# A change to a kernel

A Trainium2 kernel in Tile for eight cores. Each change is traced through the code before it is run; then its result is given, and at the end why.

## The inputs

From the reference program:

~~~python
D_MODEL = 2048
BATCH = 1
SEQ = 512
DEPTH = 1
D_MIX = D_MODEL
CHUNK = 128
SGU_GROUPS = 8
SGU_DIM = (D_MIX // 2) // SGU_GROUPS
SGU_WIDTH = SGU_GROUPS * SGU_DIM
HEAD_DIM = 64
N_Q_HEADS = (D_MIX // 2) // HEAD_DIM
N_KV_HEADS = 2
WINDOW = 128
ATTN_WIDTH = N_Q_HEADS * HEAD_DIM
KV_WIDTH = N_KV_HEADS * HEAD_DIM
IN_WIDTH = 2 * SGU_WIDTH + ATTN_WIDTH + 2 * KV_WIDTH
PEER_HEADS = 8
N_KEYS = 128
N_EXPERTS = N_KEYS * N_KEYS
PEER_TOPK = 16
D_QUERY = 256
EXPERT_BLOCK = 128
EPS = 1e-6
kernel_name = "hybrid_gmlp_swa_sink_peer_block"
_first_inputs = setup_float32
_narrow_inputs = setup_float32
_drawn_inputs = setup_float32
def setup_float32(seed: int = 0) -> dict:
    key = jax.random.key(0)
    ks = jax.random.split(key, 16)
    L = DEPTH
    def nrm(k, shape, scale):
        return jax.random.normal(k, shape, jnp.float32) * scale
    return {
        "x": nrm(ks[0], (BATCH, SEQ, D_MODEL), 1.0),
        "norm1_g": 1.0 + nrm(ks[1], (L, D_MODEL), 0.01),
        "w_in": nrm(ks[2], (L, D_MODEL, IN_WIDTH), D_MODEL ** -0.5),
        "sgu_ln_g": 1.0 + nrm(ks[3], (L, SGU_GROUPS, SGU_DIM), 0.01),
        "sgu_ln_b": nrm(ks[4], (L, SGU_GROUPS, SGU_DIM), 0.01),
        "w_spatial": nrm(ks[5], (L, SGU_GROUPS, CHUNK, CHUNK), CHUNK ** -0.5),
        "b_spatial": 1.0 + nrm(ks[6], (L, SGU_GROUPS, CHUNK), 0.01),
        "attn_sinks": nrm(ks[7], (L, N_Q_HEADS), 0.5),
        "w_out": nrm(ks[8], (L, D_MIX, D_MODEL), D_MIX ** -0.5),
        "norm2_g": 1.0 + nrm(ks[9], (L, D_MODEL), 0.01),
        "w_query": nrm(ks[10], (L, D_MODEL, PEER_HEADS * D_QUERY), D_MODEL ** -0.5),
        "sub_keys": nrm(ks[11], (L, 2, N_KEYS, D_QUERY // 2), (D_QUERY // 2) ** -0.5),
        "expert_down": nrm(ks[12], (L, N_EXPERTS, D_MODEL), D_MODEL ** -0.5),
        "expert_up": nrm(ks[13], (L, N_EXPERTS, D_MODEL), PEER_HEADS ** -0.5),
        "norm_f_g": 1.0 + nrm(ks[14], (D_MODEL,), 0.01),
    }
def setup_float32(seed=0):
    import zlib
    import numpy as np
    out = dict(_first_inputs(seed))
    spreads = {}
    factors = {}
    for name, (base, spread) in spreads.items():
        noise = np.random.default_rng([zlib.crc32(name.encode()), seed]).standard_normal(out[name].shape)
        drawn = base * np.exp(spread * noise) if base else spread * noise
        out[name] = __import__('jax').numpy.asarray(drawn.astype(out[name].dtype))
    for name, factor in factors.items():
        out[name] = (out[name] * factor).astype(out[name].dtype)
    return out
def setup_float32(seed=0):
    out = dict(_narrow_inputs(seed))
    wider = {'norm1_g': 4.32,
     'sgu_ln_g': 7.29,
     'sgu_ln_b': 7.58,
     'b_spatial': 5.83,
     'attn_sinks': 11.51,
     'norm2_g': 3.79,
     'norm_f_g': 6.27}
    for name, times in wider.items():
        mean = out[name].mean()
        out[name] = (mean + times * (out[name] - mean)).astype(out[name].dtype)
    return out
def setup_float32(seed=0):
    import zlib
    import numpy as np
    out = dict(_drawn_inputs(seed))
    spreads = {}
    factors = {}
    for name, (base, spread) in spreads.items():
        noise = np.random.default_rng([zlib.crc32(name.encode()), seed]).standard_normal(out[name].shape)
        drawn = base * np.exp(spread * noise) if base else spread * noise
        out[name] = __import__('jax').numpy.asarray(drawn.astype(out[name].dtype))
    for name, factor in factors.items():
        out[name] = (out[name] * factor).astype(out[name].dtype)
    return out
def setup_inputs():
    return {k: jnp.asarray(v).astype(jnp.bfloat16) for k, v in setup_float32(0).items()}
~~~

## The kernel

This version passes the check below. Parts that the changes do not touch are left out, as marked.

~~~python
from contextlib import ExitStack
import concourse.bass as bass
import concourse.tile as tile
from concourse import mybir
BF = mybir.dt.bfloat16
F32 = mybir.dt.float32
U32 = mybir.dt.uint32
ALU = mybir.AluOpType
ACTF = mybir.ActivationFunctionType
AX = mybir.AxisListType
ALL = ("core_a", "core_b", "hbm")
GROUPS = [list(range(8))]
EPS = 1e-6
NEG = -1e30
MARK = -3e38
def input_shard_spec():
    return {
        "sgu_ln_g": (None, ALL, None),
        "sgu_ln_b": (None, ALL, None),
        "w_spatial": (None, ALL, None, None),
        "b_spatial": (None, ALL, None),
        "attn_sinks": (None, ALL),
# ... lines 23 to 28 left out
def kernel(tc, ins, outs):
# ... lines 30 to 39 left out
    with es:
# ... lines 41 to 43 left out
        P = es.enter_context(tc.sbuf_pool(name="persist", bufs=1))
        PS = es.enter_context(tc.psum_pool(name="ps", bufs=1))
        def pg(shape=(128, 512), dt=F32, name="pg"):
            return PS.tile(list(shape), dt, name=name, tag="g", bufs=4)
        def pt(shape=(128, 1024), dt=BF, name="pt"):
            return PS.tile(list(shape), dt, name=name, tag="t", bufs=2)
        def pd(shape=(128, 1024), dt=BF, name="pd"):
            return PS.tile(list(shape), dt, name=name, tag="d", bufs=2)
        ident = P.tile([128, 128], BF, name="ident")
        blk1 = P.tile([128, 128], BF, name="blk1")
        half = P.tile([128, 1], F32, name="half")
        dT = [P.tile([128, 16, 128], BF, name=f"dT{i}") for i in range(16)]
        h2T = P.tile([128, 2, 8, 2, 256], BF, name="h2T")
        x2 = P.tile([128, 4, 256], BF, name="x2")
        gf = P.tile([128, 256], BF, name="gf")
        skT = P.tile([128, 2, 128], BF, name="skT")
        qTr = P.tile([128, 2, 512], BF, name="qTr")
        rbc2 = P.tile([128, 512], BF, name="rbc2")
        xt = P.tile([128, 4, 256], BF, name="xt")
        xr = P.tile([128, 2, 512], BF, name="xr")
        p1 = ExitStack()
        A = p1.enter_context(tc.sbuf_pool(name="p1", bufs=1))
        gsm = A.tile([16, 128], BF, name="gsm")
        wsp = A.tile([128, 128], BF, name="wsp")
        g2s = A.tile([1, 256], BF, name="g2s")
        bsp = A.tile([1, 128], BF, name="bsp")
        snk = A.tile([128, 2], BF, name="snk")
        lng = A.tile([128, 2, 128], BF, name="lng")
        sk = A.tile([128, 2, 128], BF, name="sk")
        wo = A.tile([128, 16, 256], BF, name="wo")
        xo = A.tile([128, 4, 256], BF, name="xo")
        wq = A.tile([128, 16, 256], BF, name="wq")
        dns = []
        def load_dn():
            i = len(dns)
            if 3 <= i < 5:
                dn = dflat[i + 11]
            else:
                dn = P.tile([128, 2048], BF, name="dn", tag="dn", bufs=3)[:]
            src = down_d[128 * i:128 * (i + 1), :]
            for e in range(4):
                nc.sync.dma_start(out=dn[:, 512 * e:512 * (e + 1)],
                                  in_=src[32 * e:32 * (e + 1)].rearrange("a (g c) -> g a c", g=4))
            dns.append(dn)
        def dpv(i):
            v = dns[i].bitcast(U32).rearrange("p (e b k) -> p k e b", e=4, k=8)
            nc.vector.transpose(dflat[i].bitcast(U32).rearrange("p (k e a) -> p k e a", k=8, e=4), v)
        def dpw(i, k):
            return dflat[i].rearrange("p (k e two) -> p k e two", k=8, two=2)[:, k // 2, :, k % 2]
        onef = A.tile([128, 128], F32, name="onef")
        oneb = A.tile([128, 128], BF, name="oneb")
        identf = A.tile([128, 128], F32, name="identf")
        mask = A.tile([128, 2, 256], BF, name="mask")
        kz = [A.tile([128, 512], BF, name=f"kz{h}") for h in range(2)]
        io_p = A.tile([128, 128], mybir.dt.int32, name="io_p")
        io_f = A.tile([128, 128], F32, name="io_f")
        g1T = A.tile([128, 16], F32, name="g1T")
        ss = A.tile([128, 4], F32, name="ss")
        rstd = A.tile([128, 4], F32, name="rstd")
        dg = A.tile([128, 4, 128], BF, name="dg")
        rbc1 = A.tile([128, 512], F32, name="rbc1")
        g2T = A.tile([128, 2], F32, name="g2T")
        wspT = A.tile([128, 128], BF, name="wspT")
        snf = A.tile([128, 2], F32, name="snf")
        vk = A.tile([128, 4, 192], BF, name="vk")
        vg = A.tile([128, 4, 128], BF, name="vg")
        qT = A.tile([128, 512], BF, name="qT")
        ut = A.tile([128, 512], BF, name="ut")
        uT = A.tile([128, 512], BF, name="uT")
        mx = A.tile([128, 2, 2, 2], F32, name="mx")
        nmx = A.tile([128, 2, 2, 2], F32, name="nmx")
        esk = A.tile([128, 2, 2, 2], F32, name="esk")
        den = A.tile([128, 2, 2, 2], F32, name="den")
        bst = A.tile([128, 4, 6], F32, name="bst")
        mv = A.tile([128, 4, 2], F32, name="mv")
        rs = A.tile([128, 4], F32, name="rs")
        vn = A.tile([128, 4, 128], BF, name="vn")
        aT = A.tile([128, 512], BF, name="aT")
        at = A.tile([128, 512], BF, name="at")
        gT = A.tile([128, 1], F32, name="gT")
        Cb = A.tile([128, 128], F32, name="Cb")
        rstd8 = A.tile([128, 4], F32, name="rstd8")
        nrstd8 = A.tile([128, 4], F32, name="nrstd8")
        p0 = ExitStack()
        A0 = p0.enter_context(tc.sbuf_pool(name="p0", bufs=1))
        dflat = [t[:].rearrange("p k e -> p (k e)") for t in dT]
# ... lines 130 to 132 left out
        xT = A0.tile([128, 16, 512], BF, name="xT")
        w_v = w_in.rearrange("(k p) c -> p k c", p=128)
        nc.scalar.dma_start(out=gsm[:], in_=ins["norm1_g"][0].rearrange("(k p) -> k p", p=128))
        def load_x(T):
            nc.sync.dma_start(out=xs[T], in_=x[128 * T:128 * (T + 1), :])
        def load_w(c, part):
            ks = slice(4 * c, 4 * c + 4)
            for o, n, src in (((256, 128, pid * 128 + 2048), (384, 64, (pid // 4) * 64 + 3072), (448, 64, (pid // 4) * 64 + 3200)),
                              ((0, 128, pid * 128), (128, 128, pid * 128 + 1024)))[part]:
                nc.sync.dma_start(out=wi[c][:, :, o:o + n], in_=w_v[:, ks, bass.ds(src, n)])
# ... lines 143 to 160 left out
        zero = A.tile([128, 512], BF, name="zero")
# ... lines 162 to 186 left out
        gfl = ins["norm_f_g"].rearrange("(c n) -> c n", c=8).unsqueeze(1).to_broadcast([8, 16, 256])
        def rsqrt(dst, src, scale):
            nc.gpsimd.tensor_scalar(out=dst, in0=src, scalar1=scale, scalar2=EPS, op0=ALU.mult, op1=ALU.add)
            nc.gpsimd.tensor_tensor(out=dst, in0=dst, in1=half[:, 0:1].to_broadcast([128, dst.shape[-1]]), op=ALU.pow)
        def keep_warm(n, warm=None):
            if warm is None:
                warm = pd((128, 512), F32, name="warm")
            for _ in range(n):
                nc.tensor.matmul(warm[:], zero[:, 0:128], zero[:], start=True, stop=True)
# ... lines 196 to 199 left out
        aTf = [A0.tile([128, 8, 256], BF, name=f"aTf{p}") for p in range(2)]
        bTf = [A0.tile([128, 8, 256], BF, name=f"bTf{p}") for p in range(2)]
        sq8 = [A0.tile([8, 256], BF, name=f"sq8{p}") for p in range(2)]
        C1 = ExitStack()
        cc = C1.enter_context(tc.collective(replica_groups=GROUPS, sems=8,
                                            shared_outs=[t[:] for t in aTf + bTf + sq8] + [h2T[:]]))
        bT = A0.tile([128, 512], BF, name="bT")
        scr = A0.tile([1, 8], BF, name="scr")
        def after(ap):
            nc.sync.dma_start(out=scr[:], in_=ap)
        def xpose(T):
            for hf in range(2):
                tp = pt() if hf == 0 else pd()
                for k in range(8):
                    kk = hf * 8 + k
                    nc.tensor.transpose(tp[:, 128 * k:128 * (k + 1)], xs[T][:, 128 * kk:128 * (kk + 1)], ident[:])
                dst = xT[:, hf * 8:hf * 8 + 8, 128 * T:128 * (T + 1)]
                src = tp[:].rearrange("p (k t) -> p k t", k=8)
                if hf == 0:
                    nc.vector.tensor_copy(dst, src)
                else:
                    nc.scalar.copy(dst, src)
        def sumsq(T, c0=0):
            nc.scalar.activation(out=junk[:, c0:], in_=xs[T][:, c0:], func=ACTF.Square, accum_out=ss[:, T:T + 1])
        def gain(c, part, eng=nc.vector):
            for k in range(4):
                w = wi[c][:, k, 0:256] if part else wi[c][:, k, 256:512]
                eng.tensor_scalar(out=w, in0=w, scalar1=g1T[:, 4 * c + k:4 * c + k + 1], scalar2=1.0, op0=ALU.mult, op1=ALU.mult)
        za = [pg((128, 2, 256), name=f"za{p}") for p in range(2)]
        zb = [pg((128, 2, 256), name=f"zb{p}") for p in range(2)]
        def proj(c, p, part):
            cs = slice(256 * p, 256 * p + 256)
            acc = (za, zb)[part][p]
            for k in range(4):
                kk = 4 * c + k
                w = wi[c][:, k, :]
                nc.tensor.matmul(acc[:, 0, :], w[:, 0:128] if part else w[:, 256:384], xT[:, kk, cs],
                                 start=(kk == 0), stop=False)
                for b in range(2):
                    T = 2 * p + b
                    nc.tensor.matmul(acc[:, 1, 128 * b:128 * b + 128], xT[:, kk, 128 * T:128 * (T + 1)],
                                     w[:, 128:256] if part else w[:, 384:512], start=False, stop=(kk == 15 and b == 1))
        def rstds(p):
            h = slice(2 * p, 2 * p + 2)
            rsqrt(rstd[:, h], ss[:, h], 1.0 / 2048)
            nc.gpsimd.tensor_scalar(out=rstd8[:, h], in0=rstd[:, h], scalar1=0.125, scalar2=0.0, op0=ALU.mult, op1=ALU.add)
            nc.gpsimd.tensor_scalar(out=nrstd8[:, h], in0=rstd[:, h], scalar1=-0.125, scalar2=0.0, op0=ALU.mult, op1=ALU.add)
        def rstd_row():
            for T in range(4):
                nc.gpsimd.tensor_scalar(out=dg[:, T, :], in0=ident[:], scalar1=rstd[:, T:T + 1], scalar2=1.0, op0=ALU.mult, op1=ALU.mult)
            rbp = pd((128, 512), F32, name="rbp")
            nc.tensor.matmul(rbp[:], oneb[:], dg[:].rearrange("p a b -> p (a b)"), start=True, stop=True)
            nc.scalar.copy(rbc1[:], rbp[:])
        dum = A.tile([128, 1], F32, name="dum")
        xpose(0)
# ... lines 255 to 266 left out
        sumsq(3)
        nc.scalar.activation(out=dum[:], in_=half[:], func=ACTF.Exp)
        rstds(1)
        for c in (1, 2, 3):
# ... lines 271 to 279 left out
        def params():
            nc.vector.tensor_copy(g2T[:], smq[:, 0:4:2])
            nc.vector.tensor_copy(gT[:], smq[:, 4:5])
            nc.vector.tensor_copy(wspT[:], smq[:, 128:256])
            nc.vector.tensor_copy(skT[:].rearrange("p a b -> p (a b)"), smq[:, 256:512])
        def z_keys(p):
            for b in range(2):
                T = 2 * p + b
                nc.vector.tensor_scalar(out=vk[:, T, 64:192].rearrange("p (r c) -> p r c", r=2),
                                        in0=za[p][:, 1, 128 * b:128 * b + 64].unsqueeze(1).to_broadcast([128, 2, 64]),
                                        scalar1=rstd[:, T:T + 1], scalar2=None, op0=ALU.mult)
        def z_query(p):
            cs = slice(256 * p, 256 * p + 256)
            nc.scalar.copy(qT[:, cs], za[p][:, 0, :])
        def z_values(p):
            for b in range(2):
                T = 2 * p + b
                nc.scalar.activation(out=vk[:, T, 0:64], in_=za[p][:, 1, 128 * b + 64:128 * b + 128], func=ACTF.Copy,
                                     scale=rstd[:, T:T + 1])
        def z_vg(p):
            for b in range(2):
                T = 2 * p + b
                nc.scalar.activation(out=vg[:, T, :], in_=zb[p][:, 1, 128 * b:128 * b + 128], func=ACTF.Gelu,
                                     scale=rstd[:, T:T + 1])
        def z_ut(p):
            cs = slice(256 * p, 256 * p + 256)
            nc.vector.tensor_tensor(out=ut[:, cs], in0=zb[p][:, 0, :], in1=rbc1[:, cs], op=ALU.mult)
            nc.scalar.activation(out=uT[:, cs], in_=ut[:, cs], func=ACTF.Gelu)
        def ln_stats(p):
            for T in (2 * p, 2 * p + 1):
                nc.vector.bn_stats(out=bst[:, T, :], in_=vg[:, T, :])
                nc.vector.bn_aggr(out=mv[:, T, :], in_=bst[:, T, :])
            rsqrt(rs[:, 2 * p:2 * p + 2], mv[:, 2 * p:2 * p + 2, 1], 1.0)
        def ln_apply(p):
            for T in (2 * p, 2 * p + 1):
                nc.vector.tensor_scalar(out=vn[:, T, :], in0=vg[:, T, :], scalar1=mv[:, T, 0:1], scalar2=rs[:, T:T + 1],
                                        op0=ALU.subtract, op1=ALU.mult)
        def keys(p):
            cs = slice(256 * p, 256 * p + 256)
            tk = pt((128, 256), name="tk")
            for b in range(2):
                nc.tensor.transpose(tk[:, 128 * b:128 * (b + 1)], vk[:, 2 * p + b, 64:192], ident[:])
            nc.vector.tensor_copy(kz[0][0:64, cs], tk[0:64, :])
            nc.vector.tensor_copy(kz[1][64:128, cs], tk[64:128, :])
        scs = {}
        def scores(p):
            for h in range(2):
                sc = scs[p, h] = (pg if p else pd)((128, 2, 256), F32, name="sc")
                mk = mask[:] if p == 0 else mask[:, 1, :].unsqueeze(1).to_broadcast([128, 2, 256])
                nc.tensor.matmul(sc[:], ident[:], mk, start=True, stop=False)
                for b in range(2):
                    T = 2 * p + b
                    lo = 128 if T == 0 else 0
                    nc.tensor.matmul(sc[:, b, lo:256], qT[:, 128 * T:128 * (T + 1)],
                                     kz[h][:, 128 * T - 128 + lo:128 * T + 128], start=False, stop=(b == 1))
        def maxes(p):
            for h in range(2):
                nc.vector.tensor_reduce(out=mx[:, p, h, :], in_=scs[p, h][:], axis=AX.X, op=ALU.max)
            for b in range(2):
                T = 2 * p + b
                nc.vector.scalar_tensor_tensor(out=nmx[:, p, :, b], in0=mx[:, p, :, b], scalar=nrstd8[:, T:T + 1],
                                               in1=snf[:], op0=ALU.mult, op1=ALU.min)
            nc.vector.tensor_tensor(out=esk[:, p], in0=nmx[:, p], in1=snf[:].unsqueeze(2).to_broadcast([128, 2, 2]),
                                    op=ALU.subtract)
        pb = [A.tile([128, 2, 2, 256], BF, name=f"pb{p}") for p in range(2)]
        def exps(p):
            for h in range(2):
                for b in range(2):
                    T = 2 * p + b
                    nc.scalar.activation(out=pb[p][:, h, b, :], in_=scs[p, h][:, b, :], func=ACTF.Exp,
                                         scale=rstd8[:, T:T + 1], bias=nmx[:, p, h, b:b + 1],
                                         accum_out=den[:, p, h, b:b + 1])
                if h == 0:
                    nc.scalar.activation(out=esk[:, p], in_=esk[:, p], func=ACTF.Exp)
        sps = {}
        def gated_mix(p):
            sp = sps[p] = pt((128, 256), F32, name="sp")
            for b in range(2):
                nc.tensor.matmul(sp[:, 128 * b:128 * (b + 1)], vn[:, 2 * p + b, :], wspT[:], start=(b == 0), stop=(b == 1))
        def gated_out(p):
            cs = slice(256 * p, 256 * p + 256)
            nc.vector.scalar_tensor_tensor(out=at[:, cs].rearrange("p (b t) -> p b t", b=2),
                                           in0=sps[p][:].rearrange("p (b t) -> p b t", b=2), scalar=gT[:],
                                           in1=Cb[:].unsqueeze(1).to_broadcast([128, 2, 128]), op0=ALU.mult, op1=ALU.add)
        def gated_mul(p):
            cs = slice(256 * p, 256 * p + 256)
            nc.vector.tensor_tensor(out=aT[:, cs], in0=at[:, cs], in1=uT[:, cs], op=ALU.mult)
        def gated_send(p):
            ia = cc.remote_dma_broadcast_einops(aTf[p][:], aT[:, 256 * p:256 * p + 256], remote_sem=cc.sems[p],
                                                repeat="R p x -> S p R x")
            cc.wait_inc(cc.sems[p], ia, acquire=[aTf[p][:]])
        tpps, pTs, obs = {}, {}, {}
        def norm_add(p, h):
            nc.vector.tensor_tensor(out=den[:, p, h], in0=den[:, p, h], in1=esk[:, p, h], op=ALU.add)
        def norm_rec(p, h):
            nc.vector.reciprocal(den[:, p, h], den[:, p, h])
        def att_norm(p, h):
            if h == 0:
                tpps[p] = pt((128, 2, 2, 2, 128), name="tpp")
            for b in range(2):
                nc.vector.tensor_scalar(out=pb[p][:, h, b, :], in0=pb[p][:, h, b, :], scalar1=den[:, p, h, b:b + 1],
                                        scalar2=None, op0=ALU.mult)
                for s in range(2):
                    nc.tensor.transpose(tpps[p][:, h, b, s, :], pb[p][:, h, b, 128 * s:128 * (s + 1)], ident[:])
        def att_evac(p, h):
            pT = pTs[p, h] = A.tile([128, 2, 2, 128], BF, name="pT", tag="pT", bufs=4)
            if h == 1:
                nc.scalar.copy(pT[:], tpps[p][:, h])
            else:
                nc.vector.tensor_copy(pT[:], tpps[p][:, h])
        def att_out(p, h):
            if h == 0:
                obs[p] = pt((128, 256), F32, name="ob")
            for b in range(2):
                T = 2 * p + b
                ss_ = [1] if T == 0 else [0, 1]
                for s in ss_:
                    nc.tensor.matmul(obs[p][64 * h:64 * h + 64, 128 * b:128 * (b + 1)], vk[:, T - 1 + s, 0:64],
                                     pTs[p, h][:, b, s, :], start=(s == ss_[0]), stop=(s == 1))
        def att_send(p):
            cs = slice(256 * p, 256 * (p + 1))
            nc.vector.tensor_copy(bT[:, cs], obs[p][:])
            ib = cc.remote_dma_broadcast_einops(bTf[p][:], bT[:, cs], remote_sem=cc.sems[2 + p], repeat="R p x -> S p R x")
            cc.wait_inc(cc.sems[2 + p], ib, acquire=[bTf[p][:]])
        h2l = [A0.tile([128, 2, 256], BF, name=f"h2l{p}") for p in range(2)]
        x2q = [A0.tile([128, 2, 256], BF, name=f"x2q{p}") for p in range(2)]
        ssr = [A0.tile([1, 256], BF, name=f"ssr{p}") for p in range(2)]
        xps = []
        def x_start(p, warm=0):
            xps.append([(pg if p else pd)((128, 256), F32, name="xp") for _ in range(2)])
            for _ in range(warm):
                for d in range(2):
                    nc.tensor.matmul(xps[p][d][:], zero[:, 0:128], zero[:, 0:256], start=True, stop=True)
            for d in range(2):
                for b in range(2):
                    nc.tensor.matmul(xps[p][d][:, 128 * b:128 * (b + 1)], xo[:, 2 * p + b, d:256:2], ident[:],
                                     start=(b == 0), stop=False)
        def x_part(p, z, d, last=False):
            for k in range(8):
                nc.tensor.matmul(xps[p][d][:], wo[:, 8 * z + k, d:256:2], (aTf, bTf)[z][p][:, k, :],
                                 start=False, stop=(last and k == 7))
        def x_evac(p, d):
            nc.vector.tensor_scalar(out=h2l[p][:, d, :], in0=xps[p][d][:], scalar1=g2T[:, d:d + 1], scalar2=None, op0=ALU.mult)
            nc.scalar.activation(out=x2q[p][:, d, :], in_=xps[p][d][:], func=ACTF.Square)
        def x_send(p):
            ih = cc.remote_dma_broadcast_einops(h2T[:, p].rearrange("p c d x -> p (c d x)"),
                                                h2l[p][:].rearrange("p d x -> p (d x)"),
                                                remote_sem=cc.sems[4 + p], repeat="R (i c) x -> S (R i) (c x)",
                                                sizes=dict(i=16, c=8))
            cc.wait_inc(cc.sems[4 + p], ih, acquire=[h2T[:, p]])
        def x_keep(p):
            for d in range(2):
                nc.scalar.copy(xr[:, d, 256 * p:256 * p + 256], xps[p][d][:])
        def x_sq(p):
            ssp = pt((1, 256), F32, name="ssp")
            for d in range(2):
                nc.tensor.matmul(ssp[:], oneb[:, 0:1], x2q[p][:, d, :], start=(d == 0), stop=(d == 1))
            nc.scalar.copy(ssr[p][:], ssp[:])
            isq = cc.remote_dma_broadcast_einops(sq8[p][:], ssr[p][:], remote_sem=cc.sems[6 + p], repeat="R p x -> S (R p) x")
            cc.wait_inc(cc.sems[6 + p], isq, acquire=[sq8[p][:]])
        def x_trans(T):
            xtp = pt((128, 256), name="xtp")
            for d in range(2):
                nc.tensor.transpose(xtp[:, 128 * d:128 * (d + 1)], xr[:, d, 128 * T:128 * (T + 1)], ident[:])
            nc.scalar.copy(xt[:, T, :].rearrange("p (m d) -> p d m", d=2), xtp[:].rearrange("p (d m) -> p d m", d=2))
        qps = []
        def q_part(p, k0, k1):
            if k0 == 0:
                qps.append(pg((128, 2, 256), name="qp"))
            for kk in range(k0, k1):
                for s in range(2):
                    nc.tensor.matmul(qps[p][:, s, :], wq[:, kk, 128 * s:128 * (s + 1)], h2T[:, p, kk // 2, kk % 2, :],
                                     start=(kk == 0 and s == 0), stop=(kk == 15 and s == 1))
        r2c = [A0.tile([128, 2], F32, name=f"r2c{p}") for p in range(2)]
        dg2 = [A0.tile([128, 2, 128], BF, name=f"dg2{p}") for p in range(2)]
        def r2_col(p, more=True):
            r2p = pt((128, 2), F32, name="r2p")
            for b in range(2):
                nc.tensor.matmul(r2p[:, b:b + 1], sq8[p][:, 128 * b:128 * (b + 1)], oneb[0:8, 0:1], start=True, stop=True)
            nc.vector.tensor_scalar(out=r2c[p][:], in0=r2p[:], scalar1=1.0 / 2048, scalar2=EPS, op0=ALU.mult, op1=ALU.add)
            nc.gpsimd.tensor_tensor(out=r2c[p][:], in0=r2c[p][:], in1=half[:, 0:1].to_broadcast([128, 2]), op=ALU.pow)
            if more:
                r2_dg(p)
        def r2_dg(p):
            for b in range(2):
                nc.vector.tensor_scalar(out=dg2[p][:, b, :], in0=ident[:], scalar1=r2c[p][:, b:b + 1], scalar2=None, op0=ALU.mult)
        def r2_row(p):
            rb2 = pt((128, 256), F32, name="rb2")
            nc.tensor.matmul(rb2[:], oneb[:], dg2[p][:].rearrange("p a b -> p (a b)"), start=True, stop=True)
            nc.scalar.copy(rbc2[:, 256 * p:256 * p + 256], rb2[:])
        def q_evac(p):
            cs = slice(256 * p, 256 * p + 256)
            nc.vector.tensor_tensor(out=qTr[:, :, cs], in0=qps[p][:], in1=rbc2[:, cs].unsqueeze(1).to_broadcast([128, 2, 256]),
                                    op=ALU.mult)
        def h2_scale(p, c0=0, c1=8):
            for c in range(c0, c1):
                nc.vector.tensor_tensor(out=h2T[:, p, c], in0=h2T[:, p, c], op=ALU.mult,
                                        in1=rbc2[:, 256 * p:256 * p + 256].unsqueeze(1).to_broadcast([128, 2, 256]))
        nc.vector.tensor_scalar(out=snf[:], in0=snk[:], scalar1=-1.0, scalar2=None, op0=ALU.mult)
        z_keys(0)
        z_query(0)
# ... lines 481 to 514 left out
        att_evac(0, 1)
        nc.scalar.activation(out=dum[:], in_=half[:], func=ACTF.Gelu)
        for h in range(2):
            norm_add(1, h)
# ... lines 519 to 527 left out
        cps = pt((128, 128), F32, name="cps")
        nc.tensor.matmul(cps[:], lng[:, 1, :], wspT[:], start=True, stop=False)
        nc.tensor.matmul(cps[:], oneb[0:1, :], bsp[:], start=False, stop=True)
        proj(3, 1, 1)
        att_evac(1, 0)
        att_evac(1, 1)
        ln_stats(0)
        nc.vector.tensor_copy(Cb[:], cps[:])
        z_ut(0)
        load_dn()
        x_start(0)
        att_out(1, 0)
        att_out(1, 1)
        z_vg(1)
        att_send(1)
        ln_apply(0)
        x_part(0, 1, 0)
        gated_mix(0)
        ln_stats(1)
        gated_out(0)
        gated_mul(0)
        gated_send(0)
        x_part(0, 1, 1)
        x_start(1)
        z_ut(1)
        ln_apply(1)
# ... lines 554 to 558 left out
        load_dn()
        after(bT[0:1, 256:264])
        load_dn()
        after(aT[0:1, 256:264])
        load_dn()
        x_part(1, 1, 0)
        x_part(1, 1, 1)
        dpv(0)
        dpv(1)
        x_part(0, 0, 0, True)
        x_evac(0, 0)
        x_part(0, 0, 1, True)
        x_evac(0, 1)
        x_send(0)
        x_keep(0)
        x_part(1, 0, 0, True)
        x_evac(1, 0)
        x_sq(0)
        x_part(1, 0, 1, True)
        x_evac(1, 1)
        x_send(1)
        after(h2l[1][0:1, 1, 0:8])
        for _ in range(3):
            load_dn()
        x_sq(1)
        dpv(2)
        dpv(3)
        x_keep(1)
        dpv(4)
        q_part(0, 0, 4)
        r2_col(0, False)
        nc.vector.tensor_scalar(out=io_p[:], in0=io_p[:], scalar1=15, scalar2=None, op0=ALU.bitwise_and)
        nc.vector.tensor_copy(io_f[:], io_p[:])
        nc.vector.tensor_scalar(out=blk1[:], in0=io_f[:], scalar1=0.0, scalar2=None, op0=ALU.is_equal)
        r2_dg(0)
        q_part(0, 4, 12)
        r2_row(0)
        q_part(0, 12, 16)
        h2_scale(0, 0, 3)
        r2_col(1, False)
        q_part(1, 0, 11)
        h2_scale(0, 3, 7)
        r2_dg(1)
        h2_scale(0, 7, 8)
        q_evac(0)
        r2_row(1)
        q_part(1, 11, 16)
        q_evac(1)
        C1.close()
# ... lines 608 to 611 left out
        B = es.enter_context(tc.sbuf_pool(name="p2", bufs=1))
        gat = B.tile([128, 4, 16, 128], BF, name="gat")
        io_j = B.tile([128, 128], F32, name="io_j")
        iota = B.tile([128, 128, 8], BF, name="iota")
        nc.gpsimd.iota(io_j[:], pattern=[[1, 128]], base=0, channel_multiplier=0, allow_small_or_imprecise_dtypes=True)
        nc.gpsimd.tensor_copy(iota[:], io_j[:].unsqueeze(2).to_broadcast([128, 128, 8]))
        io16_ = B.tile([128, 16], BF, name="io16")
        nc.gpsimd.tensor_copy(io16_[:], io_j[:, 0:16])
        io16 = io16_[:]
        rcv = [B.tile([16, 8, 48], BF, name=f"rcv{q}") for q in range(4)]
        Gr = [B.tile([128, 8, 16, 16], BF, name=f"Gr{q}") for q in range(4)]
        C2 = ExitStack()
        cc = C2.enter_context(tc.collective(replica_groups=GROUPS, sems=9,
                                            shared_outs=[x2[:]] + [t[:] for t in rcv] + [t[:] for t in Gr]))
        rc3s, IJWs, ohs, Gss = {}, {}, {}, {}
        def route_c(q):
            rc3 = rc3s[q] = B.tile([16, 3, 8, 16], BF, name="rc3", tag="rc3", bufs=2)
            nc.vector.tensor_copy(rc3[:], rcv[q][:].rearrange("t r (c k) -> t c r k", c=3))
        def route_p(*qs):
            for q in qs:
                ptr = pt((128, 3, 16), name="ptr")
                for c in range(3):
                    nc.tensor.transpose(ptr[:, c, :], rc3s[q][:, c].rearrange("t r k -> t (r k)"), ident[0:16, 0:16])
                IJW = IJWs[q] = B.tile([128, 3, 16], BF, name="IJW", tag="IJW", bufs=4)
                nc.scalar.copy(IJW[:], ptr[:])
        def route_o(q, tb):
            IJW = IJWs[q]
            oA = B.tile([128, 128, 8], BF, name="oA", tag="oA", bufs=2)
            oB = B.tile([128, 128, 8], BF, name="oB", tag="oB", bufs=2)
            ohs[q, tb] = oA, oB
            def bc(c):
                return IJW[:, c, 8 * tb:8 * tb + 8].unsqueeze(1).to_broadcast([128, 128, 8])
            nc.vector.tensor_tensor(out=oA[:], in0=iota[:], in1=bc(0), op=ALU.is_equal)
            nc.vector.tensor_tensor(out=oB[:], in0=iota[:], in1=bc(1), op=ALU.is_equal)
            nc.vector.tensor_tensor(out=oA[:], in0=oA[:], in1=bc(2), op=ALU.mult)
        def route_g(q, tb):
            if tb == 0:
                Gss[q] = B.tile([128, 8, 16, 16], BF, name="Gs", tag="Gs", bufs=2)
            Gs = Gss[q]
            oA, oB = ohs[q, tb]
            for t4 in range(2):
                gp = pt((128, 512), F32, name="gp")
                for u in range(4):
                    nc.tensor.matmul(gp[:, 128 * u:128 * (u + 1)], oB[:, :, 4 * t4 + u], oA[:, :, 4 * t4 + u],
                                     start=True, stop=True)
                t0 = 8 * tb + 4 * t4
                nc.scalar.copy(Gs[:, :, :, t0:t0 + 4].rearrange("p s i t -> p t (s i)"),
                               gp[:].rearrange("p (t e) -> p t e", t=4))
            if tb == 0:
# ... lines 661 to 665 left out
        ssb = B.tile([128, 4, 256], F32, name="ssb")
        def route_s(*qs):
            for q in qs:
                rsp = pt((128, 256), F32, name="rsp")
                for s in range(2):
                    nc.tensor.matmul(rsp[:, 128 * s:128 * (s + 1)], qTr[:, s, 128 * q:128 * (q + 1)], skT[:, s, :],
                                     start=True, stop=True)
                nc.scalar.copy(ssb[:, q, :], rsp[:])
        def down_tile(i, dp, mid={}):
            for kk in range(16):
                if kk in mid:
                    mid[kk]()
                nc.tensor.matmul(dp[:], dpw(i, kk), h2T[:, :, kk // 2, kk % 2, :], start=(kk == 0), stop=(kk == 15))
# ... lines 679 to 683 left out
        def topk(q):
            v = B.tile([128, 2, 16], F32, name="v", tag="v", bufs=2)
            ix = B.tile([128, 2, 16], U32, name="ix", tag="ix", bufs=2)
            ixf = B.tile([128, 2, 16], BF, name="ixf", tag="ixf", bufs=2)
            for s in range(2):
                sv = ssb[:, q, 128 * s:128 * (s + 1)]
                wk = B.tile([128, 128], F32, name="wk", tag="wk", bufs=2)
# ... lines 691 to 702 left out
            cd = B.tile([128, 16, 16], F32, name="cd", tag="cd", bufs=2)
            cw = B.tile([128, 256], F32, name="cw", tag="cw", bufs=2)
# ... lines 705 to 707 left out
            tv = B.tile([128, 16], F32, name="tv", tag="tv", bufs=2)
            ti = B.tile([128, 16], U32, name="ti", tag="ti", bufs=2)
# ... lines 710 to 719 left out
            nm = B.tile([128, 1], F32, name="nm", tag="nm", bufs=2)
            zs = B.tile([128, 1], F32, name="zs", tag="zs", bufs=2)
            nc.vector.tensor_scalar(out=nm[:], in0=tv[:, 0:1], scalar1=-1.0, scalar2=None, op0=ALU.mult)
            yield
            nc.scalar.activation(out=tv[:], in_=tv[:], func=ACTF.Exp, bias=nm[:], accum_out=zs[:])
            ab = B.tile([128, 2, 16], U32, name="ab", tag="ab", bufs=2)
            abf = B.tile([128, 2, 16], BF, name="abf", tag="abf", bufs=2)
            nc.vector.tensor_scalar(out=ab[:, 0, :], in0=ti[:], scalar1=4, scalar2=None, op0=ALU.logical_shift_right)
            yield
            nc.vector.tensor_scalar(out=ab[:, 1, :], in0=ti[:], scalar1=15, scalar2=None, op0=ALU.bitwise_and)
            yield
            nc.vector.tensor_copy(abf[:], ab[:])
            yield
            pk = B.tile([128, 3, 16], BF, name="pk", tag="pk", bufs=2)
            ef = B.tile([128, 2, 16], F32, name="ef", tag="ef", bufs=2)
            ohs_ = []
            for s in range(2):
                oh = B.tile([128, 16, 16], BF, name="oh", tag="oh", bufs=4)
                ohs_.append(oh)
                nc.vector.tensor_tensor(out=oh[:], in0=abf[:, s, :].unsqueeze(2).to_broadcast([128, 16, 16]),
                                        in1=io16.unsqueeze(1).to_broadcast([128, 16, 16]), op=ALU.is_equal)
                nc.gpsimd.tensor_tensor(out=oh[:], in0=oh[:], in1=ixf[:, s, :].unsqueeze(1).to_broadcast([128, 16, 16]),
                                        op=ALU.mult)
            yield
            yield
            for s in range(2):
                nc.vector.tensor_reduce(out=ef[:, s, :], in_=ohs_[s][:], axis=AX.X, op=ALU.add)
                yield
            nc.vector.tensor_copy(pk[:, 0:2, :], ef[:])
            yield
            nc.vector.reciprocal(zs[:], zs[:])
            yield
            nc.vector.tensor_scalar(out=pk[:, 2, :], in0=tv[:], scalar1=zs[:], scalar2=None, op0=ALU.mult)
            yield
            iq = cc.remote_dma_broadcast_einops(rcv[q][:], pk[:].rearrange("p a b -> p (a b)"), remote_sem=cc.sems[q],
                                                rearrange="R (S i) x -> S i R x", sizes=dict(i=16))
            cc.wait_inc(cc.sems[q], iq, acquire=[rcv[q][:]])
        def zipped(*gens):
            gens = list(gens)
            while gens:
                gens = [g for g in gens if next(g, 1) is None]
        def expand(i):
            while len(dns) < min(16, i + 3):
                load_dn()
            dpv(i)
            load_up()
        up = [B.tile([128, 2048], BF, name=f"up{i}") for i in range(8)]
        up = [u[:] for u in up] + [dT[i][:].rearrange("p k e -> p (k e)") for i in range(8)]
        nup = [0]
        def load_up():
            i = nup[0]
            if i == 16:
                return
            nup[0] += 1
            nc.sync.dma_start(out=up[i], in_=up_d[128 * i:128 * (i + 1), :])
        def gate(q, i0, i1):
            gv = gat[:, q, i0:i1].rearrange("p i (r t) -> p i r t", r=8)
            nc.vector.tensor_tensor(out=gv, in0=gv, in1=Gr[q][:, :, i0:i1].rearrange("p r i t -> p i r t"), op=ALU.mult)
        def x_pair(a, b):
            x_trans(a)
            x_trans(b)
        dp = pg(name="dpm")
        down_tile(1, dp, {4: lambda: x_pair(0, 1), 12: lambda: x_pair(2, 3)})
        nc.scalar.activation(out=gat[:, :, 1, :], in_=dp[:].rearrange("p (q t) -> p q t", q=4), func=ACTF.Gelu)
        ix2 = cc.remote_dma_broadcast_einops(x2[:].rearrange("p q n -> p (q n)"), xt[:].rearrange("p q n -> p (q n)"),
                                             remote_sem=cc.sems[8], rearrange="R (S i) x -> S (R i) x", sizes=dict(i=16))
        cc.wait_inc(cc.sems[8], ix2, acquire=[x2[:]])
        ev = [(topk, 0, 1, {10: (5,), 24: (6, 7)}), (expand, 8),
              (topk, 2, 3, {4: (9,), 9: (10,), 14: (11,), 20: (12,), 25: (13,)})]
        for e in ev:
# ... lines 790 to 793 left out
            while gens:
                gens = [g for g in gens if next(g, 1) is None]
                n += 1
                for t in e[3].get(n, ()):
# ... lines 798 to 801 left out
        for i in range(2, 16):
            dp = pg(name="dpm")
            if i == 13:
                route_o(0, 0)
# ... lines 806 to 809 left out
                route_c(3)
            down_tile(i, dp, {11: {8: lambda: route_p(0, 1)}, 13: {8: lambda: route_g(0, 0)}, 14: {8: lambda: route_g(0, 1)}, 15: {8: lambda: route_p(2, 3)}}.get(i, {}))
            nc.scalar.activation(out=gat[:, :, i, :], in_=dp[:].rearrange("p (q t) -> p q t", q=4), func=ACTF.Gelu)
            if i >= 7:
                load_up()
# ... lines 815 to 819 left out
        y2 = B.tile([128, 4, 256], BF, name="y2")
        epst = B.tile([128, 1], F32, name="epst")
        nc.gpsimd.memset(epst[:], EPS)
        def gemm_up(q, banks, ns, i0, i1):
            for i in range(i0, i1):
                for n in ns:
                    nc.tensor.matmul(banks[n][:], gat[:, q, i, :], up[i][:, 512 * n:512 * (n + 1)],
                                     start=(i == 0), stop=(i == 15))
        def reduce_out(q, banks, ns):
            ys = dT[8 + q][:].rearrange("p k e -> p (k e)")
            for n in ns:
                if n % 2 == 0:
                    nc.vector.tensor_copy(ys[:, 512 * n:512 * (n + 1)], banks[n][:])
                else:
                    nc.scalar.copy(ys[:, 512 * n:512 * (n + 1)], banks[n][:])
            c0, c1 = 512 * ns[0], 512 * (ns[-1] + 1)
            pr = slice(c0 // 16, c1 // 16)
            nch = (c1 - c0) // 256
            with tc.collective(replica_groups=GROUPS, shared_outs=[y2[:]], shared_ins=[ys[:, c0:c1]], sems=1) as cc:
                inc = cc.remote_dma_broadcast_einops(y2[pr, q, :], ys[:, c0:c1], remote_sem=cc.sems[0],
                                                     reduce="R (S i) (c n) -> S (c i) n", op=ALU.add,
                                                     sizes=dict(i=16, c=nch))
                cc.wait_inc(cc.sems[0], inc, acquire=[y2[pr, q, :]], acquire_for_writing=[ys[:, c0:c1]])
        def finish_tile(q, sb):
            fg = dT[12 + q][:].rearrange("p k e -> p (k e)")
            x3 = B.tile([128, 256], F32, name="x3", tag="x3", bufs=1)
            s3 = B.tile([128, 1], F32, name="s3", tag="s3", bufs=2)
            s3b = B.tile([128, 1], BF, name="s3b", tag="s3b", bufs=2)
            jk3 = B.tile([128, 256], BF, name="jk3", tag="jk3", bufs=1)
            fo = B.tile([128, 256], BF, name="fo", tag="fo", bufs=2)
            nc.vector.tensor_tensor(out=x3[:], in0=x2[:, q, :], in1=y2[:, q, :], op=ALU.add)
            nc.vector.tensor_tensor_reduce(out=jk3[:], in0=x3[:], in1=x3[:], scale=1.0, scalar=0.0, op0=ALU.mult,
                                           op1=ALU.add, accum_out=s3[:])
            nc.vector.tensor_copy(s3b[:], s3[:])
            nc.tensor.matmul(sb, blk1[:], s3b[:], start=True, stop=True)
            nc.scalar.activation(out=s3[:], in_=sb, func=ACTF.Sqrt, scale=1.0 / 2048, bias=epst[:])
            nc.vector.reciprocal(s3[:], s3[:])
            nc.vector.scalar_tensor_tensor(out=fo[:], in0=x3[:], scalar=s3[:], in1=gf[:], op0=ALU.mult, op1=ALU.mult)
            with tc.collective(replica_groups=GROUPS, shared_outs=[fg], sems=1) as cc:
                inc = cc.remote_dma_broadcast_einops(fg, fo[:], remote_sem=cc.sems[0],
                                                     repeat="R (c i) n -> S (R i) (c n)", sizes=dict(i=16, c=8))
                cc.wait_inc(cc.sems[0], inc, acquire=[fg])
            nc.sync.dma_start(out=out[0, 128 * q:128 * (q + 1), :], in_=fg)
        def banks_for(q):
            return [pg(name="yb") if q % 2 == 0 else (pt if n % 2 == 0 else pd)((128, 512), F32, name="yb2")
                    for n in range(4)]
        bk = banks_for(0)
        n = 0
        for q in (1, 2, 3):
            for tb in range(2):
                step = 2 if n else 4
                gemm_up(0, bk, range(4), n, n + step)
                n += step
                route_o(q, tb)
                route_g(q, tb)
        C2.close()
        gemm_up(0, bk, range(4), n, 16)
        for q in range(1, 4):
            gate(q, 0, 16)
        reduce_out(0, bk, range(4))
        for q in (1, 2):
            prev, bk = bk, banks_for(q)
            gemm_up(q, bk, range(4), 0, 10)
            finish_tile(q - 1, prev[0][:, 0:1])
            gemm_up(q, bk, range(4), 10, 16)
            reduce_out(q, bk, range(4))
        prev, bk = bk, banks_for(3)
        gemm_up(3, bk, range(2), 0, 16)
        reduce_out(3, bk, range(2))
        gemm_up(3, bk, range(2, 4), 0, 6)
        finish_tile(2, prev[0][:, 0:1])
        lo, hi = slice(0, 64), slice(64, 128)
        fg = dT[15][:].rearrange("p k e -> p (k e)")
        ys = dT[11][:].rearrange("p k e -> p (k e)")
        yr = Gr[0][:].rearrange("p r i t -> p r (i t)")
        x3 = B.tile([128, 256], F32, name="x3", tag="x3", bufs=1)
        x3s = B.tile([128, 256], BF, name="fo", tag="fo", bufs=2)
        junk3 = B.tile([128, 256], BF, name="jk3", tag="jk3", bufs=1)
        s3 = B.tile([128, 1], F32, name="s3l")
        s3b = B.tile([128, 1], BF, name="s3lb")
        r3 = B.tile([16, 1], F32, name="r3")
        rg = B.tile([128, 1], F32, name="rg")
        fl = dT[12][:].rearrange("p k e -> p (k e)")
        ps, sb = bk[0], prev[1][:, 0:1]
        with tc.collective(replica_groups=GROUPS, shared_outs=[fg, Gr[0][:], rg[:]], sems=4) as cc:
            nc.vector.tensor_tensor(out=x3[lo], in0=x2[lo, 3, :], in1=y2[lo, 3, :], op=ALU.add)
            nc.vector.tensor_tensor(out=x3s[lo], in0=x3[lo], in1=gf[lo], op=ALU.mult)
            nc.scalar.activation(out=junk3[lo], in_=x3[lo], func=ACTF.Square, accum_out=s3[lo])
            ia = cc.remote_dma_broadcast_einops(fg[:, 0:1024], x3s[lo], remote_sem=cc.sems[0],
                                                repeat="R (c i) n -> S (R i) (c n)", sizes=dict(i=16, c=4))
            gemm_up(3, bk, range(2, 4), 6, 16)
            iy = 0
            for n in (2, 3):
                c0 = 512 * n
                nc.scalar.copy(ys[:, c0:c0 + 256], bk[n][:, 0:256])
                nc.vector.tensor_copy(ys[:, c0 + 256:c0 + 512], bk[n][:, 256:512])
                iy += cc.remote_dma_broadcast_einops(yr[32 * n:32 * n + 32], ys[:, c0:c0 + 512], remote_sem=cc.sems[1],
                                                     rearrange="R (S i) (c n) -> S (c i) R n", sizes=dict(i=16, c=2))
            cc.wait_inc(cc.sems[1], iy, acquire=[yr])
            nc.tensor.matmul(ps[hi, 0:256], ident[hi, hi], x2[hi, 3, :], start=True, stop=False)
            for r in range(8):
                nc.tensor.matmul(ps[hi, 0:256], ident[hi, hi], yr[hi, r, :], start=False, stop=(r == 7))
            nc.vector.tensor_tensor(out=x3s[hi], in0=ps[hi, 0:256], in1=gf[hi], op=ALU.mult)
            ib = cc.remote_dma_broadcast_einops(fg[:, 1024:2048], x3s[hi], remote_sem=cc.sems[2],
                                                repeat="R (c i) n -> S (R i) (c n)", sizes=dict(i=16, c=4))
            nc.scalar.activation(out=junk3[hi], in_=ps[hi, 0:256], func=ACTF.Square, accum_out=s3[hi])
            nc.vector.tensor_copy(s3b[:], s3[:])
            nc.tensor.matmul(sb, blk1[:], s3b[:], start=True, stop=True)
            nc.scalar.activation(out=r3[:], in_=sb[0:16], func=ACTF.Sqrt, scale=1.0 / 2048, bias=epst[0:16])
            nc.vector.reciprocal(r3[:], r3[:])
            ir = cc.remote_dma_broadcast_einops(rg[:], r3[:], remote_sem=cc.sems[3], repeat="R i o -> S (R i) o")
            cc.wait_inc(cc.sems[0], ia, acquire=[fg[:, 0:1024]])
            cc.wait_inc(cc.sems[3], ir, acquire=[rg[:]])
            nc.vector.tensor_scalar(out=fl[:, 0:1024], in0=fg[:, 0:1024], scalar1=rg[:], scalar2=None, op0=ALU.mult)
            nc.sync.dma_start(out=out[0, 384:512, 0:1024], in_=fl[:, 0:1024])
            cc.wait_inc(cc.sems[2], ib, acquire=[fg[:, 1024:2048]])
            nc.vector.tensor_scalar(out=fl[:, 1024:1536], in0=fg[:, 1024:1536], scalar1=rg[:], scalar2=None, op0=ALU.mult)
            nc.scalar.activation(out=fl[:, 1536:2048], in_=fg[:, 1536:2048], func=ACTF.Copy, scale=rg[:])
            nc.sync.dma_start(out=out[0, 384:512, 1024:2048], in_=fl[:, 1024:2048])
~~~

## The check

Each version is built for the chip and then run in the instruction-level simulator with its race detector on. The run must end, and the outputs must be finite and agree with the reference within bounds. A version can fail by a data race, a semaphore race, a deadlock, NaN or inf, wrong values, a read of memory that it has not written, or a refusal by the build. The simulator fills memory that was never written with NaN and refuses most reads of bytes that still belong to an earlier tile. Tile gives a tile its slot at its first write; tiles of one tag take their slots in the order in which the code first writes them, while other ready work may be reordered; a deadlock over slots is found when the kernel is built. The race detector takes semaphore waits and drains, with what follows from them, as order. Queue order serves between TensorE's matmuls and transposes, except in the row-tile case below; on another engine it does not order a compute instruction's write after an earlier compute instruction's read, whatever the distance. It also counts as data races, when nothing orders them, two engines on one PSUM bank and 32-partition quadrant, reads included; two matmuls from different row tiles of one tiling mode into one bank and quadrant; and two Pool instructions in which different Q7 cores both read or both write the same 16 partitions, the cores being counted from each operand's start partition. A wait on an engine's compute instruction covers its earlier compute instructions. Most reads of SBUF or PSUM bytes last written under another tensor's name are refused, padding included.

## Change 1, to the kernel above

~~~diff
--- before.py
+++ after.py
@@ -309,7 +309,8 @@
             for T in (2 * p, 2 * p + 1):
                 nc.vector.bn_stats(out=bst[:, T, :], in_=vg[:, T, :])
                 nc.vector.bn_aggr(out=mv[:, T, :], in_=bst[:, T, :])
-            rsqrt(rs[:, 2 * p:2 * p + 2], mv[:, 2 * p:2 * p + 2, 1], 1.0)
+            nc.gpsimd.tensor_scalar(out=rs[:, 2 * p:2 * p + 2], in0=mv[:, 2 * p:2 * p + 2, 1], scalar1=EPS, scalar2=-0.5,
+                                    op0=ALU.add, op1=ALU.pow)
         def ln_apply(p):
             for T in (2 * p, 2 * p + 1):
                 nc.vector.tensor_scalar(out=vn[:, T, :], in0=vg[:, T, :], scalar1=mv[:, T, 0:1], scalar2=rs[:, T:T + 1],
@@ -535,9 +536,9 @@
         nc.vector.tensor_copy(Cb[:], cps[:])
         z_ut(0)
         load_dn()
-        x_start(0)
         att_out(1, 0)
         att_out(1, 1)
+        x_start(0)
         z_vg(1)
         att_send(1)
         ln_apply(0)
@@ -562,7 +563,6 @@
         after(aT[0:1, 256:264])
         load_dn()
         x_part(1, 1, 0)
-        x_part(1, 1, 1)
         dpv(0)
         dpv(1)
         x_part(0, 0, 0, True)
@@ -571,12 +571,15 @@
         x_evac(0, 1)
         x_send(0)
         x_keep(0)
+        x_part(1, 1, 1)
         x_part(1, 0, 0, True)
         x_evac(1, 0)
         x_sq(0)
         x_part(1, 0, 1, True)
         x_evac(1, 1)
         x_send(1)
+        x_trans(0)
+        x_trans(1)
         after(h2l[1][0:1, 1, 0:8])
         for _ in range(3):
             load_dn()
@@ -591,9 +594,12 @@
         nc.vector.tensor_copy(io_f[:], io_p[:])
         nc.vector.tensor_scalar(out=blk1[:], in0=io_f[:], scalar1=0.0, scalar2=None, op0=ALU.is_equal)
         r2_dg(0)
-        q_part(0, 4, 12)
+        q_part(0, 4, 9)
+        x_trans(2)
+        x_trans(3)
+        q_part(0, 9, 14)
         r2_row(0)
-        q_part(0, 12, 16)
+        q_part(0, 14, 16)
         h2_scale(0, 0, 3)
         r2_col(1, False)
         q_part(1, 0, 11)
@@ -779,7 +785,7 @@
             x_trans(a)
             x_trans(b)
         dp = pg(name="dpm")
-        down_tile(1, dp, {4: lambda: x_pair(0, 1), 12: lambda: x_pair(2, 3)})
+        down_tile(1, dp)
         nc.scalar.activation(out=gat[:, :, 1, :], in_=dp[:].rearrange("p (q t) -> p q t", q=4), func=ACTF.Gelu)
         ix2 = cc.remote_dma_broadcast_einops(x2[:].rearrange("p q n -> p (q n)"), xt[:].rearrange("p q n -> p (q n)"),
                                              remote_sem=cc.sems[8], rearrange="R (S i) x -> S (R i) x", sizes=dict(i=16))
@@ -840,7 +846,7 @@
                                                      reduce="R (S i) (c n) -> S (c i) n", op=ALU.add,
                                                      sizes=dict(i=16, c=nch))
                 cc.wait_inc(cc.sems[0], inc, acquire=[y2[pr, q, :]], acquire_for_writing=[ys[:, c0:c1]])
-        def finish_tile(q, sb):
+        def finish_tile(q, sb, hold=False):
             fg = dT[12 + q][:].rearrange("p k e -> p (k e)")
             x3 = B.tile([128, 256], F32, name="x3", tag="x3", bufs=1)
             s3 = B.tile([128, 1], F32, name="s3", tag="s3", bufs=2)
@@ -859,7 +865,8 @@
                 inc = cc.remote_dma_broadcast_einops(fg, fo[:], remote_sem=cc.sems[0],
                                                      repeat="R (c i) n -> S (R i) (c n)", sizes=dict(i=16, c=8))
                 cc.wait_inc(cc.sems[0], inc, acquire=[fg])
-            nc.sync.dma_start(out=out[0, 128 * q:128 * (q + 1), :], in_=fg)
+            if not hold:
+                nc.sync.dma_start(out=out[0, 128 * q:128 * (q + 1), :], in_=fg)
         def banks_for(q):
             return [pg(name="yb") if q % 2 == 0 else (pt if n % 2 == 0 else pd)((128, 512), F32, name="yb2")
                     for n in range(4)]
@@ -887,7 +894,7 @@
         gemm_up(3, bk, range(2), 0, 16)
         reduce_out(3, bk, range(2))
         gemm_up(3, bk, range(2, 4), 0, 6)
-        finish_tile(2, prev[0][:, 0:1])
+        finish_tile(2, prev[0][:, 0:1], True)
         lo, hi = slice(0, 64), slice(64, 128)
         fg = dT[15][:].rearrange("p k e -> p (k e)")
         ys = dT[11][:].rearrange("p k e -> p (k e)")
@@ -899,6 +906,7 @@
         s3b = B.tile([128, 1], BF, name="s3lb")
         r3 = B.tile([16, 1], F32, name="r3")
         rg = B.tile([128, 1], F32, name="rg")
+        ho = B.tile([1, 8], BF, name="ho")
         fl = dT[12][:].rearrange("p k e -> p (k e)")
         ps, sb = bk[0], prev[1][:, 0:1]
         with tc.collective(replica_groups=GROUPS, shared_outs=[fg, Gr[0][:], rg[:]], sems=4) as cc:
@@ -907,14 +915,20 @@
             nc.scalar.activation(out=junk3[lo], in_=x3[lo], func=ACTF.Square, accum_out=s3[lo])
             ia = cc.remote_dma_broadcast_einops(fg[:, 0:1024], x3s[lo], remote_sem=cc.sems[0],
                                                 repeat="R (c i) n -> S (R i) (c n)", sizes=dict(i=16, c=4))
-            gemm_up(3, bk, range(2, 4), 6, 16)
+            gemm_up(3, bk, range(2, 4), 6, 13)
+            gemm_up(3, bk, (2,), 13, 16)
+            gemm_up(3, bk, (3,), 13, 16)
             iy = 0
             for n in (2, 3):
                 c0 = 512 * n
-                nc.scalar.copy(ys[:, c0:c0 + 256], bk[n][:, 0:256])
-                nc.vector.tensor_copy(ys[:, c0 + 256:c0 + 512], bk[n][:, 256:512])
+                if n == 2:
+                    nc.vector.tensor_copy(ys[:, c0:c0 + 512], bk[n][:])
+                else:
+                    nc.scalar.copy(ys[:, c0:c0 + 512], bk[n][:])
                 iy += cc.remote_dma_broadcast_einops(yr[32 * n:32 * n + 32], ys[:, c0:c0 + 512], remote_sem=cc.sems[1],
                                                      rearrange="R (S i) (c n) -> S (c i) R n", sizes=dict(i=16, c=2))
+            nc.sync.dma_start(out=ho[:], in_=ys[0:1, 1536:1544])
+            nc.sync.dma_start(out=out[0, 256:384, :], in_=dflat[14])
             cc.wait_inc(cc.sems[1], iy, acquire=[yr])
             nc.tensor.matmul(ps[hi, 0:256], ident[hi, hi], x2[hi, 3, :], start=True, stop=False)
             for r in range(8):
@@ -935,4 +949,4 @@
             cc.wait_inc(cc.sems[2], ib, acquire=[fg[:, 1024:2048]])
             nc.vector.tensor_scalar(out=fl[:, 1024:1536], in0=fg[:, 1024:1536], scalar1=rg[:], scalar2=None, op0=ALU.mult)
             nc.scalar.activation(out=fl[:, 1536:2048], in_=fg[:, 1536:2048], func=ACTF.Copy, scale=rg[:])
-            nc.sync.dma_start(out=out[0, 384:512, 1024:2048], in_=fl[:, 1024:2048])
+            nc.scalar.dma_start(out=out[0, 384:512, 1024:2048], in_=fl[:, 1024:2048])
~~~

### Trace

1. Hunks in order.
 - `ln_stats`: `rsqrt` on `rs[:, 2p:2p+2]` becomes one Pool `tensor_scalar`, add EPS then pow -0.5.
 - `x_start(0)` moves behind `att_out(1, 0/1)`; tag "d" against tag "t".
 - `x_part(1, 1, 1)` moves behind `x_keep(0)`; bank `xps[1][1]`.
 - `x_trans(0)`, `x_trans(1)` now follow `x_send(1)`: tag "t", `xr`, `xt`.
 - `q_part(0, ...)` is cut at 4, 9, 14, 16; `x_trans(2)`, `x_trans(3)` sit inside; `r2_row(0)` follows k=13.
 - `down_tile(1, dp)` loses its `mid` map.
 - `finish_tile` gains `hold`; tile 2 is called with True.
 - New `ho` [1, 8] BF.
 - Last `gemm_up` is split, evacuations become one engine per bank, two sync DMAs are added, and the final DMA goes to the scalar queue.

2. `ln_stats`. New: `in0=mv[:, 2*p:2*p+2, 1], scalar1=EPS, scalar2=-0.5, op0=ALU.add, op1=ALU.pow`. Shapes: in0 is [128, 2] F32 with step 2, out is [128, 2] F32, both SBUF, so Pool's ban on PSUM is not touched. Value: old was (var*1.0 + EPS) raised to `half`; new is (var + EPS)^-0.5. The fill of `half` is in left-out lines; `rsqrt` needs -0.5 there to be a reciprocal root, so the two agree. var >= 0 and EPS > 0 keep the base positive, so no NaN arises here. Does the Pool accept pow in a two-op scalar form? The printed code uses pow on Pool in `tensor_tensor`, and two-op `tensor_scalar` on Pool with immediates; this pairing is new, and the Trainium skill does not say that it is barred. It stays a small open risk. The removed pair had a Pool read of another Pool result in place; now there is no such chain. `bn_aggr` on VectorE writes `mv`, and Tile puts the wait; `ln_apply` reads `rs` after. All starts are partition 0, so core k keeps partitions 16k..16k+15 and no two cores meet.

3. `x_start(0)` move. It first writes two "d" tiles; `att_out(1, 0)` first writes `ob` of tag "t". Within each tag the order is unchanged: "d" gets xp, xp; "t" gets `cps`, `ob`, then `sp`. Does anything between need `xps[0]`? Its first later use is `x_part(0, 1, 0)`, after `ln_apply(0)`, so it comes after the start=True matmuls at b=0. Order kept.

4. `x_part(1, 1, 1)` move. PE order for `xps[1][1]`: `x_start(1)` with start at b=0, then eight matmuls with `start=False, stop=False`, then `x_part(1, 0, 1, True)` with stop at k=7. The new place is before `x_part(1, 0, 0, True)`, which writes the other bank `xps[1][0]`, and before `x_part(1, 0, 1, True)`. Could another start clear its bits? Each xp tile takes its own padded bank, and interleaved groups on `xps[0][*]` are in other banks. The sum is the same set of terms. `bTf[1]` keeps its contents until A0 closes, and nothing printed rewrites it.

5. `x_trans(0)`, `x_trans(1)`. Reads `xr[:, d, 128T:128T+128]`: T=0 columns 0..127, T=1 columns 128..255. Writer: `x_keep(0)`, `nc.scalar.copy(xr[:, d, 0:256], xps[0][d])` for d=0 and 1, printed earlier. T=2 and 3 read columns 256..511, written by `x_keep(1)`, which comes before `q_part(0, 0, 4)`, hence before their new place. All bytes are written under the name `xr`.
 Slots of "t" in order: ssp0, xtp0, xtp1, ssp1, r2p0, xtp2, xtp3, rb2(0), r2p1, rb2(1). With two slots xtp1 takes ssp0's, released by the ACT copy into `ssr[0]`; ssp1 takes xtp0's, released by the `xt` copy; r2p0 waits for xtp1; xtp2 for ssp1; xtp3 for r2p0, which VectorE reads in `r2_col(0, False)`; rb2(0) waits for xtp2. Does any release wait on a later writer? Each reader depends only on its own tile's PE write and on earlier results. `r2_col(0, False)` needs `sq8[0]`, sent in `x_sq(0)`, earlier than all of these. On the peers the same program sends it before any wait on it. No cycle.
 Bank use: [128, 256] BF is 512 bytes; d=0 and d=1 are each 128 columns, even and 4-byte aligned, so 2-byte transposes land in place. A transpose clears bits in its bank, but no accumulation is open in a "t" bank then.

6. `q_part` cuts: ranges 0..3, 4..8, 9..13, 14..15 cover 16 without overlap. `qps.append` happens only at `k0 == 0`; start only at kk=0, s=0; stop at kk=15, s=1. `r2_row(0)` writes a "t" bank, not `qps[0]`. It needs `dg2[0]` from `r2_dg(0)`, printed earlier. `h2_scale(0, 0, 3)` rewrites `h2T[:, 0, 0..2]` after the last `q_part(0, ...)`, and its reads are tracked by Tile.

7. `down_tile(1, dp)` with the default `{}`: `kk in mid` is false sixteen times. `xt` for T=0..3 must be full before `ix2`; step 5 gives all four copies earlier. `xt` is in the persistent pool, so closing p0 and p1 does not drop it.

8. `hold`. Tile 2: `fg = dT[14]`, filled by the broadcast and acquired by `cc.wait_inc(..., acquire=[fg])`. The store is now `in_=dflat[14]`, the same tile's flat view. Who writes dT[14] between? Later names: fg=dT[15], ys=dT[11], fl=dT[12]; shared_outs are dT[15], Gr[0], rg. None is dT[14]. Rows 256:384 are still stored once; rows for q=0 and 1 keep the default `hold=False`. The source is therefore intact at the late read.

9. `gemm_up` split. i=6..12 on banks 2 and 3, then i=13,14,15 on bank 2, then 13,14,15 on bank 3; stop at i=15 in each; start at i=0 lies in the earlier call. `ns=(2,)` iterates properly. Evacuation: n=2 `tensor_copy` on VectorE of [128, 512] F32 to `ys[:, 1024:1536]`; n=3 ACT copy to `ys[:, 1536:2048]`. Bank 2 is tag "t" and bank 3 tag "d", so PE filling bank 3 while VectorE reads bank 2 is no collision. Old code had two engines on one bank; now there is one.
 `reduce_out(3, bk, range(2))` ended with columns 0:1024 acquired for writing; columns 1024.. are disjoint from those.

10. `ho`. Sync DMA reads `ys[0:1, 1536:1544]`, written by the n=3 ACT copy; the remote send also only reads `ys`. Nothing reads `ho`, so it merely holds the sync queue until that copy is done. Does the hold block something that copy needs? The copy needs only bank 3's matmuls, so no.
 Space: persist is 104,992 bytes per partition. The p2 tiles printed: gat 16,384, io_j 512, iota 2,048, io16 32, rcv 3,072, Gr 16,384, rc3 1,536, IJW 384, oA/oB 8,192, Gs 8,192, ssb 4,096, `topk` tiles 9,024, up 32,768, y2 2,048, epst 32, x3 1,024, s3 and s3b 128, jk3 512, fo 1,024, four small last tiles 128: 107,520. Sum 212,512 against about 212,800; with `ho` at 32 bytes, 212,544. It fits by less than 300, barring tiles in the left-out lines of `topk` and around it, which are unseen.

11. Final DMA on the scalar queue: reads `fl[:, 1024:2048]`, written by VectorE (1024:1536) and ACT (1536:2048). Queue order on ACT is not completion of its own write, but Tile puts semaphores on both writers. It is a plain bf16 copy, legal for HWDGE. Its out columns 1024:2048 are disjoint from the sync store's 0:1024.

12. Weighing. No race, slot cycle or lost write was found. The remaining doubts are the Pool add-pow form and the thin space margin, both refusals by the build. The riskiest new access is the late store from dT[14]; the last collective's `shared_outs=[fg, Gr[0][:], rg[:]]` with fg = dT[15] closes it. The version is expected to pass.

Verdict before the run: it passes the check (chance of passing: 87 in 100).

### Result

The version was refused by the build.

~~~text
AssertionError: tensor_scalar on nc.gpsimd: op0=add and op1=pow must each be one of bypass, add, subtract, mult, max, min, is_equal, is_gt, is_ge, is_le, is_lt, the Pool engine's TENSOR_SCALAR op set (neuron-cc: NCC_IXCG966 "Instruction engine check failed (Pool)"; a bit-vector op pair is a Vector-engine-only form there, NCC_IBIR766). not_equal and the bit-vector ops run on nc.vector.tensor_scalar; divide, pow, mod and abs_max on neither engine's tensor_scalar
~~~

## Trying a fix

Step 2 of the trace asked whether Pool takes pow in a two-op scalar form and left it as an open risk. The message answers: `op0=add` is in Pool's set, `op1=pow` is not, and VectorE's `tensor_scalar` lacks pow too. The repair keeps the add on Pool and takes pow from `tensor_tensor` with `half`.

~~~diff
--- before.py
+++ after.py
@@ -310,6 +310,8 @@
                 nc.vector.bn_stats(out=bst[:, T, :], in_=vg[:, T, :])
                 nc.vector.bn_aggr(out=mv[:, T, :], in_=bst[:, T, :])
-            nc.gpsimd.tensor_scalar(out=rs[:, 2 * p:2 * p + 2], in0=mv[:, 2 * p:2 * p + 2, 1], scalar1=EPS, scalar2=-0.5,
-                                    op0=ALU.add, op1=ALU.pow)
+            nc.gpsimd.tensor_scalar(out=rs[:, 2 * p:2 * p + 2], in0=mv[:, 2 * p:2 * p + 2, 1], scalar1=EPS, scalar2=0.0,
+                                    op0=ALU.add, op1=ALU.add)
+            nc.gpsimd.tensor_tensor(out=rs[:, 2 * p:2 * p + 2], in0=rs[:, 2 * p:2 * p + 2],
+                                    in1=half[:, 0:1].to_broadcast([128, 2]), op=ALU.pow)
         def ln_apply(p):
             for T in (2 * p, 2 * p + 1):
~~~

Both ops of the Pool `tensor_scalar` are now in the listed set, and the pow has the form that `rsqrt` and `r2_col` already use in the passing kernel, with the same `half` and [128, 2] shape. No tile or count is added by the patch. The refusal may have hidden a second fault: the slot order around the moved `x_trans` calls, the late store of `dflat[14]`, or the SBUF total with `ho`, as some lines are left out. These leave a moderate risk. Chance of passing: 77 in 100.

The patched version passed the check.

The run confirms that the refusal came from the add-pow pair: with `pow` in a `tensor_tensor`, the version builds and passes; it was not run on a chip. The patch cures the fault for the check. It gives up the single-instruction form in `ln_stats`, which is again two Pool instructions, as `rsqrt` was; the other hunks stay. The patch takes its exponent from `half`, whose fill is in left-out lines. They passed together, so no hunk is proven alone.

## Why change 1 failed

The deciding rule comes from the build's message: the ops of a `tensor_scalar` are held to that instruction's own set on its engine, whatever the same engine takes in a `tensor_tensor`. In the passing kernel `rsqrt` kept within it: its `tensor_scalar` used only `mult` and `add`, and the power was a separate `nc.gpsimd.tensor_tensor` with `half` as the exponent.

On a chip. The build refuses this version, so no program exists and nothing reaches a chip.

The trace in hindsight. Step 2 went wrong. It asked "Does the Pool accept pow in a two-op scalar form?" and answered with "The printed code uses pow on Pool in `tensor_tensor`, and two-op `tensor_scalar` on Pool with immediates". Legality was carried over from one instruction to another, and the doubt was left as "a small open risk". The lack of a stated ban permits nothing. Step 12 still listed this form as a possible refusal by the build, yet it concluded wrongly that the version would pass.

The printed hint was `rsqrt`: it spends a second Pool instruction only on the power, and `r2_col` also gives the power a Pool `tensor_tensor` of its own, with VectorE doing the scale and add. No `tensor_scalar` printed in the passing kernel uses `pow`, on any engine.

Step 10's total can be recounted only in part, since lines of `topk` and others are left out; the refusal does not turn on space. The patched version keeps the hunks of steps 3 to 11 and passes, so they hid no second fault that the check reports.

To carry over. When a change folds an ALU op from `tensor_tensor` into a `tensor_scalar`, check that op against that instruction's own op set; `pow` on Pool's `tensor_tensor` does not make it legal in `tensor_scalar`.
